# A change to a kernel

A Trainium2 kernel in raw Bass. Each change is traced through the code before it is run; then its result is given, and at the end why.

## The inputs

From the reference program:

~~~python
D_MODEL = 1024
BATCH = 1
SEQ = 1024
DEPTH = 1
N_META = 16
HEAD_DIM = 64
CONF_HEADS = 8
SC_HEADS = 8
CONF_W = CONF_HEADS * HEAD_DIM
SC_W = SC_HEADS * HEAD_DIM
MIX_W = CONF_W + SC_W
PROJ_W = 2 * CONF_W + 3 * SC_W
CONF_KERNEL = 31
SC_KERNEL = 3
N_GROUPS = 4
EXPERTS_PER_GROUP = 8
N_EXPERTS = N_GROUPS * EXPERTS_PER_GROUP
TOP_K_EXPERT = 2
D_EXPERT = 512
MOE_BLOCK = 256
EPS = 1e-6
kernel_name = "hymba_conformer_shortconv_hier_moe"
_drawn_inputs = setup_inputs
def setup_inputs(seed: int = 0) -> dict:
    key = jax.random.key(seed)
    ks = jax.random.split(key, 20)
    f32 = jnp.float32
    nrm = lambda k, shape, scale: jax.random.normal(k, shape, f32) * scale
    return {
        "x": nrm(ks[0], (BATCH, SEQ, D_MODEL), 1.0),
        "meta_tokens": nrm(ks[1], (N_META, D_MODEL), 1.0),
        "norm_mix_g": 1.0 + nrm(ks[2], (DEPTH, D_MODEL), 0.02),
        "w_in": nrm(ks[3], (DEPTH, D_MODEL, PROJ_W), D_MODEL ** -0.5),
        "conf_dw_w": nrm(ks[4], (DEPTH, CONF_KERNEL, CONF_W), CONF_KERNEL ** -0.5),
        "conf_dw_b": nrm(ks[5], (DEPTH, CONF_W), 0.02),
        "conf_ln_g": 1.0 + nrm(ks[6], (DEPTH, CONF_W), 0.02),
        "conf_ln_b": nrm(ks[7], (DEPTH, CONF_W), 0.02),
        "sc_conv_w": nrm(ks[8], (DEPTH, SC_KERNEL, SC_W), SC_KERNEL ** -0.5),
        "w_out": nrm(ks[9], (DEPTH, MIX_W, D_MODEL), MIX_W ** -0.5),
        "norm_ffn_g": 1.0 + nrm(ks[10], (DEPTH, D_MODEL), 0.02),
        "w_router_group": nrm(ks[11], (DEPTH, D_MODEL, N_GROUPS), D_MODEL ** -0.5),
        "b_router_group": nrm(ks[12], (DEPTH, N_GROUPS), 0.01),
        "w_router_expert": nrm(ks[13], (DEPTH, D_MODEL, N_EXPERTS), D_MODEL ** -0.5),
        "b_router_expert": nrm(ks[14], (DEPTH, N_EXPERTS), 0.01),
        "w_exp_gate": nrm(ks[15], (DEPTH, N_EXPERTS, D_MODEL, D_EXPERT), D_MODEL ** -0.5),
        "w_exp_up": nrm(ks[16], (DEPTH, N_EXPERTS, D_MODEL, D_EXPERT), D_MODEL ** -0.5),
        "w_exp_down": nrm(ks[17], (DEPTH, N_EXPERTS, D_EXPERT, D_MODEL), D_EXPERT ** -0.5),
        "final_norm_g": 1.0 + nrm(ks[18], (D_MODEL,), 0.02),
    }
def setup_inputs(seed=0):
    import zlib
    import numpy as np
    out = dict(_drawn_inputs(seed))
    spreads = {}
    factors = {'conf_ln_g': 3.148,
     'conf_ln_b': 3.46,
     'norm_ffn_g': 2.668,
     'b_router_group': 5.206,
     'b_router_expert': 5.513,
     'final_norm_g': 2.913}
    for name, (base, spread) in spreads.items():
        noise = np.random.default_rng([zlib.crc32(name.encode()), seed]).standard_normal(out[name].shape)
        drawn = base * np.exp(spread * noise) if base else spread * noise
        out[name] = __import__('jax').numpy.asarray(drawn.astype(out[name].dtype))
    for name, factor in factors.items():
        out[name] = (out[name] * factor).astype(out[name].dtype)
    return out
~~~

## The kernel

This version passes the check below. Parts that the changes do not touch are left out, as marked.

~~~python
import concourse.bass as bass
from concourse import mybir
from concourse.alu_op_type import AluOpType as ALU
ACT = mybir.ActivationFunctionType
AX = mybir.AxisListType
F32 = mybir.dt.float32
F32R = mybir.dt.float32r
I32 = mybir.dt.int32
U32 = mybir.dt.uint32
P = 128
D = 1024
KD = D // P
META = 16
SEQ = 1024
NT = SEQ // P
# ... lines 16 to 18 left out
TAPS, STAPS = 31, 3
# ... lines 20 to 26 left out
NG, NEG = 4, 8
NE = NG * NEG
NL = NG + NE
# ... lines 30 to 35 stand in the diff
EPS = 1e-6
OOB = 4096
class Tally:
    def __init__(self, eng, sem):
        self.eng, self.sem, self.n, self.term = eng, sem, 0, None
    def value(self):
        return self.n if self.term is None else self.term + self.n
    def step(self, ins):
        ins.then_inc(self.sem, 1)
        self.n += 1
        self.eng.wait_ge(self.sem, self.value())
    def loop(self, i, per, first=0):
        self.saved, self.per, self.first = self.n, per, first
        self.term = (i - first) * per if first else i * per
    def end(self, trips):
# ... lines 51 to 53 left out
def trunk(nc, x, meta, w_in, chan, g_mix, w_out, g_ffn, w_rt, b_rt, w_gate, w_up, w_down, g_fin, out):
    hn_rows = nc.dram_tensor("hn_rows", (SEQ, D), F32).ap()
    y_rows = nc.dram_tensor("y_rows", (2 * SEQ, D), F32).ap()
    R1, R2, R3, R4, ST, SM = 0, 66560, 107520, 140288, 157056, 206208
    base0 = (nc.sbuf_base + 31) // 32 * 32
    def at(name, shape, dt, offset):
        return nc.alloc_sbuf_tensor_at(name, shape, dt, offset=base0 + offset)
# ... lines 61 to 78 left out
    x_sc = r("x_sc", [P, 2, D])
    g_mix_b = r("g_mix_b", [P, D])
    x_sq = r("x_sq", [P, D])
    r = Bump(R4, ST)
# ... lines 83 to 86 left out
    r = Bump(R4, ST)
    sq = r("sq", [P, 2, NJ, 512])
    wo_hi = at("wo_hi", [P, KD, D], F32R, R1)
    wo_lo = at("wo_lo", [P, KD, D], F32R, R1 + KD * D * 4)
    r = Bump(R2, R3)
    m_hi = r("m_hi", [P, 2, KD, P], F32R)
    m_lo = r("m_lo", [P, 2, KD, P], F32R)
    x_res = r("x_res", [P, 2, D])
    std = at("std", [P, 2, 512], F32, r.o)
    rstd = at("rstd", [P, 2, 512], F32, r.o + 4096)
    hn = r("hn", [P, 2, D])
    hn_t = r("hn_t", [P, KD, P])
    g_ffn_b = r("g_ffn_b", [P, D])
    r = Bump(R4, ST)
    tri = r("tri", [P, P])
    ones = r("ones", [P, P])
    tri_r = r("tri_r", [P, P], F32R)
    ones_r = r("ones_r", [P, P], F32R)
# ... lines 105 to 111 stand in the diff
    a1 = r("a1", [P, NT, NG, NEG])
    a2 = r("a2", [P, NT, NG, NEG])
    a12 = r("a12", [P, NT, NE], F32R)
    dest = r("dest", [P, NT, NE])
    prod = r("prod", [P, NT, NE])
    more = r("more", [P, 7, NE])
    b_sq = r("b_sq", [P, D])
    r = Bump(R2, R3)
    one_r = r("one_r", [P, 2 * NT, P], F32R)
    one_s = r("one_s", [P, 2 * NT, SLOTS])
    val_s = r("val_s", [P, 2 * NT, 3, SLOTS], F32R)
# ... lines 123 to 126 left out
    sel = r("sel", [P, NT, NEG])
    sel2 = r("sel2", [P, NT, NEG])
    key = r("key", [P, NT, NEG])
    o1 = r("o1", [P, NT, NEG])
    o2 = r("o2", [P, NT, NEG])
# ... lines 132 to 135 left out
    w_inv = r("w_inv", [P, SLOTS])
    dd = r("dd", [P, 2, NT])
    dd_i = r("dd_i", [P, 2, NT], I32)
    sl_i = r("sl_i", [P, 2, NT], I32)
    ro_i = r("ro_i", [P, 2, NT], I32)
    sl_f = r("sl_f", [P, 2, NT])
    ro_f = r("ro_f", [P, 2, NT])
    nblk = r("nblk", [P, NE])
# ... lines 144 to 156 stand in the diff
    x_g = r("x_g", [P, D])
    y_sb = r("y_sb", [P, D])
    hid = r("hid", [P, F])
    sil = r("sil", [P, F])
# ... lines 161 to 168 stand in the diff
    chan_sb = r("chan_sb", [P, NJ * NCH])
    logit = r("logit", [P, NT, NL])
    w_rt_sb = r("w_rt_sb", [P, KD, NL])
    b_rt_b = r("b_rt_b", [P, NL])
    stat = r("stat", [P, 3, 32])
    eps = r("eps", [P, 1])
    gidx = r("gidx", [P, SLOTS], I32)
    sidx = r("sidx", [P, SLOTS], I32)
# ... lines 177 to 183 stand in the diff
    param_in = [sem(f"param_in{i}") for i in range(5)]
    g2_in = sem("g2_in")
    g3_in = sem("g3_in")
    x_full = [sem(f"x_full{i}") for i in range(NX)]
    wi_full = [sem(f"wi_full{i}") for i in range(ROLES)]
# ... lines 189 to 195 stand in the diff
    act_own = sem("act_own")
    dve_own = sem("dve_own")
    eps_ok = sem("eps_ok")
# ... lines 199 to 221 left out
    op_done = sem("op_done")
# ... lines 223 to 233 left out
    inv_in = sem("inv_in")
    inv_out = sem("inv_out")
# ... lines 236 to 247 stand in the diff
    xt_done = sem("xt_done")
    xt_h = sem("xt_h")
    xt_l = sem("xt_l")
    sil_done = sem("sil_done")
# ... lines 252 to 264 left out
    A0C, BC, FC = 0, 9, 17
    def bank(q, b):
# ... lines 267 to 272 stand in the diff
        return slice(256 * q, 256 * q + 256)
    def split8(ap):
# ... lines 275 to 278 left out
    def _(sp):
# ... lines 280 to 284 left out
        sp.dma_start(stage[:, GL, :], w_in[GL]).then_inc(wi_full[GL], 16)
        for n in range(NX, NT + 1):
            if n == NT:
                sp.dma_start(stage[:, UU, :], w_in[UU]).then_inc(wi_full[UU], 16)
# ... lines 289 to 291 left out
        for q in (CC, VV, BB):
            sp.dma_start(stage[:, q, :], w_in[q]).then_inc(wi_full[q], 16)
        for k in range(KD - 1):
            sp.dma_start(stage[:, WO_SLOT[k], :], w_out[k * P:(k + 1) * P, :]).then_inc(wo_full[k], 16)
        sp.dma_start(w_rt_sb[:], w_rt.rearrange("(k p) n -> p k n", p=P)).then_inc(param_in[2], 16)
        sp.dma_start(b_rt_b[:], b_rt.partition_broadcast(P)).then_inc(param_in[3], 16)
        with sp.Fori(0, NJ - 1) as j:
            for q in range(ROLES):
                sp.wait_ge(wi_l, ROLES * j + q + 1)
                sp.dma_start(stage[:, q, :], w_in[bass.ds(ROLES * j + ROLES + q, 1)].rearrange("a p n -> (a p) n")).then_inc(wi_full[q], 16)
        sp.wait_ge(wi_l, ROLES * NJ)
        sp.dma_start(stage[:, WO_SLOT[7], :], w_out[7 * P:8 * P, :]).then_inc(wo_full[7], 16)
        sp.wait_ge(proj, NJ * ROLES * 3)
# ... lines 305 to 326 stand in the diff
                sp.dma_start(hn_rows[bass.ds((2 * i + par) * P, P), :], hn[:, par, :]).then_inc(hn_out[par], 16)
                sp.dma_start(x_res[:, par, :], x[bass.ds((2 * i + par + 2) * P, P), :]).then_inc(xr_full[par], 16)
# ... lines 329 to 343 stand in the diff
            for k in range(2):
                sp.dma_start(ys[:, t, k, :], y_rows[k * SEQ + t * P:k * SEQ + (t + 1) * P, :]).then_inc(ys_full[t], 16)
# ... lines 346 to 351 left out
    def _(pool):
        own = Tally(pool, pool_own)
        nc.gpsimd.memset(x_in[:, 0, :], 0.0).then_inc(meta_zero, 1)
        own.step(nc.gpsimd.memset(ident[:], 0.0))
        nc.gpsimd.affine_select(out=ident[:], in_=ident[:], compare_op=ALU.not_equal, fill=1.0, base=0,
                                pattern=[[-1, P]], channel_multiplier=1).then_inc(consts, 1)
        nc.gpsimd.memset(ones_cw[:], 1.0 / CW).then_inc(consts, 1)
        def wi_low(q, count):
            pool.wait_ge(wi_h, count)
            nc.gpsimd.tensor_tensor(wi_lo[:, q, :], stage[:, q, :], wi_hi[:, q, :].bitcast(F32), ALU.subtract).then_inc(wi_l, 1)
        with pool.Fori(0, NJ) as j:
            for q in range(ROLES):
                wi_low(q, ROLES * j + q + 1)
        for k in range(KD):
            pool.wait_ge(wo_h, k + 1)
            nc.gpsimd.tensor_tensor(wo_lo[:, k, :], stage[:, WO_SLOT[k], :], wo_hi[:, k, :].bitcast(F32),
                                    ALU.subtract).then_inc(wo_l, 1)
# ... lines 369 to 371 left out
        own.step(nc.gpsimd.affine_select(out=tri[:], in_=tri[:], compare_op=ALU.is_gt, fill=0.0, base=0,
                                         pattern=[[1, P]], channel_multiplier=-1))
        nc.gpsimd.tensor_copy(ones_r[:], ones[:]).then_inc(rconsts, 1)
# ... lines 375 to 393 stand in the diff
        def gather(g, copies):
            if not isinstance(g, int) or g:
                pool.wait_ge(xt_done, g)
            nc.gpsimd.tensor_copy(gidx_cur[:], column(gidx, g)).then_inc(idx_ok, 1)
            pool.wait_ge(idx_ok, copies)
            nc.gpsimd.indirect_dma_start(out=x_g[:], out_offset=None, in_=hn_rows,
                                         in_offset=bass.IndirectOffsetOnAxis(ap=gidx_cur[:, 0:1].bitcast(U32), axis=0),
                                         bounds_check=g + SEQ - 1, oob_is_err=False).then_inc(gathered, 16)
        def scatter(g, copies):
            if not isinstance(g, int) or g:
                pool.wait_ge(y_out, g * 16)
            nc.gpsimd.tensor_copy(sidx_cur[:], column(sidx, g)).then_inc(idx_ok, 1)
            pool.wait_ge(idx_ok, copies)
            pool.wait_ge(y_ev, g + 1)
            nc.gpsimd.indirect_dma_start(out=y_rows,
                                         out_offset=bass.IndirectOffsetOnAxis(ap=sidx_cur[:, 0:1].bitcast(U32), axis=0),
# ... lines 410 to 415 left out
        with pool.Fori(1, MAX_LAST + 1) as i:
            with pool.If(i < last):
# ... lines 418 to 423 left out
    def _(act):
        own = Tally(act, act_own)
        act.wait_ge(eps_ok, 1)
        def mean_root(src, junk_out, column, done):
# ... lines 428 to 430 left out
            nc.scalar.activation(rt, ssq, ACT.Sqrt, bias=eps[:], scale=1.0 / D).then_inc(done, 1)
# ... lines 432 to 440 left out
        def wi_split(q, full):
            act.wait_ge(wi_full[q], full)
            nc.scalar.copy(wi_hi[:, q, :], stage[:, q, :]).then_inc(wi_h, 1)
# ... lines 444 to 454 left out
        def body_a(j, split_next):
# ... lines 456 to 462 left out
            for b, (t0, n) in enumerate(BLK):
                act.wait_ge(proj, 15 * j + 6 + b + 1)
                nc.scalar.copy(c_sb[:, t0:t0 + n], bank(CC, b)[:, 0:n]).then_inc(ev_act, 1)
# ... lines 466 to 475 left out
        for k in range(KD):
            act.wait_ge(wo_full[k], 16)
            nc.scalar.copy(wo_hi[:, k, :], stage[:, WO_SLOT[k], :]).then_inc(wo_h, 1)
        def m_split(t, par):
            if not isinstance(t, int) or t >= 2:
                act.wait_ge(op_done, t - 1)
            nc.scalar.copy(m_hi[:, par], rows(t)).then_inc(mh_done, 1)
# ... lines 483 to 486 left out
        def deviation(h):
            act.wait_ge(var_done, h + 1)
            nc.scalar.activation(std[:, h, :], ps[:, 6 + h, :], ACT.Sqrt, bias=eps[:]).then_inc(std_done, 1)
# ... lines 490 to 510 left out
        def hnt_copy(t):
            act.wait_ge(hturned, t + 1)
            for b in range(2):
                ins = nc.scalar.copy(hn_t[:, 4 * b:4 * b + 4, :], split8(ps[:, 4 + b, :]))
            ins.then_inc(hnt_done, 1)
        b_root(0)
        with act.Fori(0, 3) as i:
# ... lines 518 to 522 left out
            own.end(3)
        hnt_copy(6)
        b_root(7)
        hnt_copy(7)
        act.wait_ge(exp_in, 1)
# ... lines 528 to 538 stand in the diff
                ins = nc.scalar.copy(xt_hi[:, 4 * b:4 * b + 4, :], ps[:, 4 + b, :].rearrange("p (k c) -> p k c", c=P))
            ins.then_inc(xt_h, 1)
# ... lines 541 to 598 stand in the diff
            nc.scalar.activation(stat[:, 1, FC + t:FC + t + 1], stat[:, 0, FC + t:FC + t + 1], ACT.Sqrt, bias=eps[:],
                                 scale=1.0 / D).then_inc(froot, 1)
    @block.vector
    def _(dve):
# ... lines 603 to 612 left out
        def a0_lo(n, t0, w):
            dve.wait_ge(xh_done, n + 1)
            for b in range(2):
                hi, lo = (a[:, 4 * b:4 * b + 4, t0:t0 + w] for a in (xn_hi, xn_lo))
                ins = v.tensor_tensor(lo, split8(ps[:, 4 + 2 * (n % 2) + b, :])[:, :, 0:w], hi.bitcast(F32), ALU.subtract)
# ... lines 618 to 627 left out
        def body_a(j, first, second):
# ... lines 629 to 634 left out
            def taps(lo, hi):
                y = line(0)
                for k in range(lo, hi):
                    src = a_buf[:, k:k + SEQ]
# ... lines 639 to 660 left out
            for k in range(STAPS):
                src = cv[:, META - STAPS + 1 + k:META - STAPS + 1 + k + SEQ]
# ... lines 663 to 682 left out
        def center(h):
            dve.wait_ge(mean_done, h + 1)
            for j in range(NJ):
                v.tensor_tensor(mix[:, j, half(h)], mix[:, j, half(h)], ps[:, 4 + h, :], ALU.subtract).then_inc(cent_done, 1)
# ... lines 687 to 699 left out
        def m_low(t, par):
            dve.wait_ge(mh_done, t + 1)
            v.tensor_tensor(m_lo[:, par], rows(t), m_hi[:, par].bitcast(F32), ALU.subtract).then_inc(ml_done, 1)
        def h_rows(t, par, full):
            dve.wait_ge(xr_full[par], full)
            dve.wait_ge(op_done, t + 1)
# ... lines 706 to 718 left out
        def logits(t, par):
            dve.wait_ge(rt_done, t + 1)
            o = logit[:, bass.ds(t, 1), :].rearrange("p a n -> p (a n)") if not isinstance(t, int) else logit[:, t, :]
            v.tensor_tensor(o, ps[:, 6 + par, 0:NL], b_rt_b[:], ALU.add).then_inc(lg_done, 1)
# ... lines 723 to 737 left out
        with dve.Fori(0, 2) as i:
# ... lines 739 to 744 left out
            own.end(2)
        logits(5, 1)
        h_rows(7, 1, 64)
        hn_rows_of(7, 1, 48)
# ... lines 749 to 755 stand in the diff
        def spread(ap, n):
            return ap.unsqueeze(2).broadcast_to([P, ap.shape[1], n])
# ... lines 758 to 761 left out
        v.tensor_tensor(g_sh[:], lg_g, spread(m_g, NG), ALU.subtract).then_inc(exp_in, 1)
        def first_max(src, top, n, keybuf, onehot):
            step(v.tensor_tensor(keybuf, src, spread(top, n), ALU.is_equal))
            step(v.tensor_tensor(keybuf, keybuf, over_tiles(rev[:, NEG - n:NEG]), ALU.mult))
            step(v.tensor_reduce(k_m, keybuf, AX.X, ALU.max))
            step(v.tensor_tensor(onehot, keybuf, spread(k_m, n), ALU.is_equal))
        first_max(lg_g, m_g, NG, g_key[:], g_one[:])
        one4 = g_one[:].unsqueeze(3).broadcast_to([P, NT, NG, NEG])
        step(v.tensor_tensor(a1[:], lg_e, one4, ALU.mult))
        step(v.tensor_reduce(sel[:], a1[:].rearrange("p t g e -> p t e g"), AX.X, ALU.add))
        step(v.tensor_reduce(m_1, sel[:], AX.X, ALU.max))
        first_max(sel[:], m_1, NEG, key[:], o1[:])
        step(v.scalar_tensor_tensor(out=sel2[:], in0=o1[:], scalar=-3.0e38, in1=sel[:], op0=ALU.mult, op1=ALU.add))
        step(v.tensor_reduce(m_2, sel2[:], AX.X, ALU.max))
        v.tensor_tensor(diff, m_2, m_1, ALU.subtract).then_inc(exp_in, 1)
        first_max(sel2[:], m_2, NEG, key[:], o2[:])
        for a, o in ((a1, o1), (a2, o2)):
            step(v.tensor_tensor(a[:], o[:].unsqueeze(2).broadcast_to([P, NT, NG, NEG]), one4, ALU.mult))
        flat1, flat2 = (a[:].rearrange("p t g e -> p t (g e)") for a in (a1, a2))
        v.tensor_tensor(a12[:], flat1, flat2, ALU.add).then_inc(a_ready, 1)
# ... lines 782 to 789 left out
        step(v.tensor_tensor(wk_lo[:], wk[:], wk_hi[:].bitcast(F32), ALU.subtract))
        dve.wait_ge(ranks, 1)
        step(v.tensor_tensor(more[:], over_tiles(ps[:, 6, 0:NE], 7), thr[:], ALU.is_gt))
        step(v.tensor_reduce(nblk[:], more[:].rearrange("p b e -> p e b"), AX.X, ALU.add))
        step(v.tensor_scalar(nblk[:], nblk[:], 1.0, None, ALU.add))
        step(v.tensor_tensor_scan(s_end[:], ones[:, 0:NE], nblk[:], 0.0, ALU.mult, ALU.add))
        step(v.tensor_tensor(s_beg[:], s_end[:], nblk[:], ALU.subtract))
        step(v.scalar_tensor_tensor(out=dest[:], in0=over_tiles(s_beg[:]), scalar=float(P),
                                    in1=ps[:, 7, 0:NT * NE].rearrange("p (t e) -> p t e", e=NE), op0=ALU.mult, op1=ALU.add))
        for k, a in enumerate((flat1, flat2)):
            step(v.tensor_tensor(prod[:], dest[:], a, ALU.mult))
            step(v.tensor_reduce(dd[:, k, :], prod[:], AX.X, ALU.add))
        step(v.tensor_copy(dd_i[:], dd[:]))
        step(v.tensor_scalar(sl_i[:], dd_i[:], 7, None, ALU.arith_shift_right))
        step(v.tensor_scalar(ro_i[:], dd_i[:], P - 1, None, ALU.bitwise_and))
        step(v.tensor_copy(sl_f[:], sl_i[:]))
        step(v.tensor_copy(ro_f[:], ro_i[:]))
        for k in range(2):
            a = slice(k * NT, k * NT + NT)
            v.tensor_tensor(one_r[:, a, :], over_tiles(iota_r[:]), spread(ro_f[:, k, :], P), ALU.is_equal).then_inc(inv_in, 1)
            v.tensor_tensor(one_s[:, a, :], over_tiles(iota_s[:]), spread(sl_f[:, k, :], SLOTS), ALU.is_equal).then_inc(inv_in, 1)
            dve.wait_ge(inv_in, 5 * k + 2)
# ... lines 812 to 832 stand in the diff
                ins = v.tensor_tensor(xt_lo[:, 4 * b:4 * b + 4, :], split8(ps[:, 4 + b, :]),
                                      xt_hi[:, 4 * b:4 * b + 4, :].bitcast(F32), ALU.subtract)
            ins.then_inc(xt_l, 1)
# ... lines 836 to 882 stand in the diff
            v.scalar_tensor_tensor(out=ys[:, t, 1, :], in0=ys[:, t, 0, :], scalar=stat[:, 2, FC + t:FC + t + 1],
                                   in1=g_fin_b[:], op0=ALU.mult, op1=ALU.mult).then_inc(o_done, 1)
        dve.wait_ge(g3_in, 16)
        for t in range(NT):
            dve.wait_ge(ys_full[t], 32)
            step(v.tensor_tensor(split8(ys[:, t, 0, :]), rows(t), split8(ys[:, t, 0, :]), ALU.add))
            v.tensor_tensor(ys[:, t, 0, :], ys[:, t, 0, :], ys[:, t, 1, :], ALU.add).then_inc(z_done, 1)
# ... lines 890 to 894 left out
    def _(pe):
        mm = nc.tensor.matmul
        def three(o, s_hi, s_lo, m_hi_, m_lo_, start, stop):
            mm(o, s_hi, m_hi_, start=start, stop=False)
            mm(o, s_hi, m_lo_, start=False, stop=False)
            return mm(o, s_lo, m_hi_, start=False, stop=stop)
        pe.wait_ge(consts, 2)
        def turn(src, banks, step_k):
            for k in range(KD):
                ins = nc.tensor.transpose(ps[:, banks + k // 4, (k % 4) * P:(k % 4 + 1) * P],
                                          src[:, k:D:KD] if step_k else src[:, k * P:(k + 1) * P], ident[:])
# ... lines 906 to 960 left out
        def out_proj(t, par):
# ... lines 962 to 964 left out
            for b in range(2):
                for k in range(KD):
                    ins = three(ps[:, 2 * par + b, :], m_hi[:, par, k, :], m_lo[:, par, k, :],
                                wo_hi[:, k, 512 * b:512 * b + 512], wo_lo[:, k, 512 * b:512 * b + 512], k == 0, k == KD - 1)
            ins.then_inc(op_done, 1)
        def turn_h(t, par):
            pe.wait_ge(hn_done, t + 1)
            if not isinstance(t, int) or t >= 1:
                pe.wait_ge(hnt_done, t)
            turn(hn[:, par, :], 4, False).then_inc(hturned, 1)
        def router(t, par):
            pe.wait_ge(hnt_done, t + 1)
            for k in range(KD):
                ins = mm(ps[:, 6 + par, 0:NL], hn_t[:, k, :], w_rt_sb[:, k, :], start=k == 0, stop=k == KD - 1)
            ins.then_inc(rt_done, 1)
        pe.wait_ge(wo_l, KD)
# ... lines 981 to 984 left out
        with pe.Fori(0, 3) as i:
            for k in range(2):
                out_proj(2 * i + 2 + k, k)
                router(2 * i + k, k)
                turn_h(2 * i + 1 + k, 1 - k)
# ... lines 990 to 996 stand in the diff
        mm(ps[:, 7, 0:NT * NE], tri_r[:], a12[:].rearrange("p t e -> p (t e)"), start=True, stop=False)
        for t in range(NT - 1):
            ins = mm(ps[:, 7, (t + 1) * NE:NT * NE].rearrange("p (t e) -> p t e", e=NE), ones_r[:],
                     a12[:, t, :].unsqueeze(1).broadcast_to([P, NT - 1 - t, NE]), start=False, stop=t == NT - 2)
        ins.then_inc(ranks, 1)
        for a in range(2 * NT):
            if a % NT == 0:
                pe.wait_ge(inv_in, 5 * (a // NT) + 5)
            ins = mm(ps[:, 6, 0:3 * SLOTS], one_r[:, a, :], val_s[:, a].rearrange("p k s -> p (k s)"),
# ... lines 1006 to 1014 stand in the diff
        def turn_hid(s):
            pe.wait_ge(hid_done, s + 1)
# ... lines 1017 to 1063 stand in the diff
           final_norm_g):
    import numpy as np
    import concourse.bacc as bacc
# ... lines 1067 to 1071 left out
    parts = a["w_in"][0].reshape(KD, P, 5, NJ, P)[:, :, [1, 0, 3, 4, 2]]
    w_in_l = np.ascontiguousarray(parts.transpose(3, 2, 1, 0, 4)).reshape(NJ * ROLES, P, KD * P)
    chan = np.concatenate([a["cw"][0], a["cb"], a["lg"], a["lb"], a["sw"][0]], axis=0)
    chan = np.ascontiguousarray(chan.reshape(NCH, NJ, P).transpose(2, 1, 0)).reshape(P, NJ * NCH)
    arrays = {
# ... lines 1077 to 1080 left out
        "w_gate": a["wg"][0], "w_up": a["wu"][0], "w_down": a["wd"][0], "g_fin": a["g_fin"],
# ... lines 1082 to 1085 left out
    args.append(nc.dram_tensor("out_0", (SEQ, D), F32, kind="ExternalOutput").ap())
    trunk(nc, *args)
    r = run_bass_kernel_spmd(nc, [{f"in_{k}": v for k, v in arrays.items()}], core_ids=[0])
    return r.results[0]["out_0"].reshape(1, SEQ, D)
~~~

## The check

Each version is built for the chip and then run in the instruction-level simulator with its race detector on. The run must end, and the outputs must be finite and agree with the reference within bounds. A version can fail by a data race, a semaphore race, a deadlock, NaN or inf, wrong values, a read of memory that it has not written, or a refusal by the build. The simulator fills memory that was never written with NaN and refuses most reads of bytes that still belong to an earlier tile.

## Change 1, to the kernel above

~~~diff
--- before.py
+++ after.py
@@ -30,6 +30,8 @@
 F = 512
 KF = F // P
 GUC, DNC = 8, 4
+NC = GUC + DNC
+RING = 6
 MAXB = 2 * SEQ // P
 MAX_LAST = NE + MAXB - 2
 SLOTS = MAX_LAST + 4
@@ -105,7 +107,6 @@
     iota_r = r("iota_r", [P, P])
     iota_s = r("iota_s", [P, SLOTS])
     part = r("part", [P, 1])
-    part1 = r("part1", [P, 1])
     rev = r("rev", [P, NEG])
     thr = r("thr", [P, 7, NE])
     asg_id = r("asg_id", [P, 2, NT])
@@ -144,13 +145,11 @@
     s_end = r("s_end", [P, NE])
     s_beg = r("s_beg", [P, NE])
     junk = r("junk", [P, NE])
-    tab = r("tab", [P, 3])
-    gu_hi = at("gu_hi", [P, GUC, D], F32R, R1)
-    gu_lo = at("gu_lo", [P, GUC, D], F32R, R1 + GUC * D * 4)
-    dn_hi = at("dn_hi", [P, DNC, D], F32R, R2)
-    dn_lo = at("dn_lo", [P, DNC, D], F32R, R2 + DNC * D * 4)
-    xt_hi = at("xt_hi", [P, KD, P], F32R, R2 + 2 * DNC * D * 4)
-    xt_lo = at("xt_lo", [P, KD, P], F32R, R2 + 2 * DNC * D * 4 + D * 4)
+    tab = r("tab", [P, 1])
+    raw = at("raw", [P, ST // 4 + NC * D], F32, R1)
+    ring = [at(f"ring{i}", [P, 2, D], F32R, R1 + NC * D * 4 + 8 * D * i if i < 2 else R2 + 8 * D * (i - 2)) for i in range(RING)]
+    xt_hi = at("xt_hi", [P, KD, P], F32R, R2 + 8 * D * (RING - 2))
+    xt_lo = at("xt_lo", [P, KD, P], F32R, R2 + 8 * D * (RING - 2) + D * 4)
     r = Bump(R4, ST)
     ht_hi = r("ht_hi", [P, KF, P], F32R)
     ht_lo = r("ht_lo", [P, KF, P], F32R)
@@ -161,8 +160,8 @@
     r = Bump(R1, R3)
     ys = r("ys", [P, NT, 2, D])
     f_sq = r("f_sq", [P, D])
-    g_fin_b = at("g_fin_b", [P, D], F32, R2 + 2 * DNC * D * 4)
-    stage = at("stage", [P, GUC + DNC, D], F32, ST)
+    g_fin_b = at("g_fin_b", [P, D], F32, R2 + 8 * D * (RING - 2))
+    stage = at("stage", [P, NC, D], F32, ST)
     r = Bump(SM, SM + 6624)
     ident = r("ident", [P, P])
     ones_cw = r("ones_cw", [P, P])
@@ -177,7 +176,9 @@
     wgt = r("wgt", [P, SLOTS])
     gidx_cur = r("gidx_cur", [P, 1], I32)
     sidx_cur = r("sidx_cur", [P, 1], I32)
-    slot_tab = r("slot_tab", [1, 3 * SLOTS + 1], I32)
+    slot_expert = r("slot_expert", [1, SLOTS], I32)
+    slot_even = r("slot_even", [1, SLOTS], I32)
+    expert_last = r("expert_last", [1, NE], I32)
     ps = nc.alloc_psum_tensor("ps", [P, 8, 512], F32)
     def sem(name):
         return nc.alloc_semaphore(name)
@@ -189,7 +190,7 @@
     wo_full = [sem(f"wo_full{i}") for i in range(KD)]
     xr_full = [sem(f"xr_full{i}") for i in range(2)]
     hn_out = [sem(f"hn_out{i}") for i in range(2)]
-    st_full = [sem(f"st_full{i}") for i in range(GUC + DNC)]
+    st_full = [sem(f"st_full{i}") for i in range(NC)]
     consts = sem("consts")
     rconsts = sem("rconsts")
     pool_own = sem("pool_own")
@@ -236,12 +237,9 @@
     tab_in = sem("tab_in")
     tab_out = sem("tab_out")
     tables = sem("tables")
-    gu_h = sem("gu_h")
-    gu_l = sem("gu_l")
-    dn_h = sem("dn_h")
-    dn_l = sem("dn_l")
-    gu_used = sem("gu_used")
-    dn_used = sem("dn_used")
+    part_h = sem("part_h")
+    part_l = sem("part_l")
+    used = sem("used")
     idx_ok = sem("idx_ok")
     xg_zero = sem("xg_zero")
     gathered = sem("gathered")
@@ -267,6 +265,11 @@
         return ps[:, (3 * q + b) % 8, :]
     def rows(t):
         return mix[:, :, bass.ds(t * P, P)] if not isinstance(t, int) else mix[:, :, t * P:(t + 1) * P]
+    def raw_chunk(even, c):
+        if isinstance(even, int):
+            o = even * (ST // 4) + c * D
+            return raw[:, o:o + D]
+        return raw[:, bass.ds(even * (ST // 4) + c * D, D)]
     def half(h):
         return slice(512 * h, 512 * h + 512)
     def quarter(q):
@@ -305,22 +308,21 @@
         sp.dma_start(g_ffn_b[:], g_ffn.partition_broadcast(P)).then_inc(g2_in, 16)
         for t in range(2):
             sp.dma_start(x_res[:, t, :], x[t * P:(t + 1) * P, :]).then_inc(xr_full[t], 16)
-        def load_expert(e, first, n, waits):
-            for c in range(first, first + n):
-                if waits is not None:
-                    s, v = waits
-                    sp.wait_ge(s, v + (c - first) + 1)
-                if c < GUC:
-                    src, q = (w_up if c % 2 else w_gate), c // 2
-                    ap = src[e].rearrange("(p k) f -> p (k f)", k=KD)[:, q * D:(q + 1) * D] if isinstance(e, int) else \
-                        src[bass.ds(e, 1)].rearrange("a (p k) f -> (a p) (k f)", k=KD)[:, q * D:(q + 1) * D]
-                else:
-                    q = c - GUC
-                    ap = w_down[e].rearrange("(p k) d -> p (k d)", k=KF)[:, q * D:(q + 1) * D] if isinstance(e, int) else \
-                        w_down[bass.ds(e, 1)].rearrange("a (p k) d -> (a p) (k d)", k=KF)[:, q * D:(q + 1) * D]
-                sp.dma_start(stage[:, c, :], ap).then_inc(st_full[c], 16)
+        def load_chunk(e, c, even):
+            if c < GUC:
+                src, k, q = (w_up if c % 2 else w_gate), KD, c // 2
+            else:
+                src, k, q = w_down, KF, c - GUC
+            if isinstance(e, int):
+                ap = src[e].rearrange("(p k) f -> p (k f)", k=k)
+            else:
+                ap = src[bass.ds(e, 1)].rearrange("a (p k) f -> (a p) (k f)", k=k)
+            if not isinstance(e, int) or e:
+                sp.wait_ge(st_full[c], e * 16)
+            sp.dma_start(raw_chunk(even, c), ap[:, q * D:(q + 1) * D]).then_inc(st_full[c], 16)
         sp.wait_ge(wo_l, KD)
-        load_expert(0, 0, GUC + DNC, None)
+        for c in range(NC):
+            load_chunk(0, c, 1)
         with sp.Fori(0, 3) as i:
             for par in range(2):
                 sp.wait_ge(hn_done, 2 * i + par + 1)
@@ -329,15 +331,35 @@
         for t in (6, 7):
             sp.wait_ge(hn_done, t + 1)
             sp.dma_start(hn_rows[t * P:(t + 1) * P, :], hn[:, t % 2, :]).then_inc(hn_out[t % 2], 16)
-        load_expert(1, 0, GUC, (gu_l, 0))
-        with sp.Fori(0, NE - 2) as e:
-            load_expert(e + 2, 0, GUC, (gu_l, e * GUC + GUC))
-            load_expert(e + 1, GUC, DNC, (dn_l, e * DNC))
-        load_expert(NE - 1, GUC, DNC, (dn_l, DNC * (NE - 2)))
+        sp.wait_ge(op_done, NT)
+        for c in range(NC):
+            load_chunk(1, c, 0)
         sp.wait_ge(tables, 1)
-        last = sp.value_load(slot_tab[0:1, 3 * SLOTS:3 * SLOTS + 1], min_val=NE - 1, max_val=MAX_LAST)
+        def last_slot(e):
+            return sp.value_load(expert_last[0:1, bass.ds(e, 1)] if not isinstance(e, int) else expert_last[0:1, e:e + 1],
+                                 min_val=0, max_val=MAX_LAST)
+        def load_gate_up(e, even):
+            slot = last_slot(e - 2)
+            for c in range(GUC):
+                sp.wait_ge(part_l, slot * NC + c + 1)
+                load_chunk(e, c, even)
+        def load_down(e, even):
+            slot = last_slot(e - 2)
+            for c in range(GUC, NC):
+                sp.wait_ge(part_l, slot * NC + NC + c + 1)
+                load_chunk(e, c, even)
+        load_gate_up(2, 1)
+        with sp.Fori(0, (NE - 4) // 2) as i:
+            load_gate_up(2 * i + 3, 0)
+            load_down(2 * i + 2, 1)
+            load_gate_up(2 * i + 4, 1)
+            load_down(2 * i + 3, 0)
+        load_gate_up(NE - 1, 0)
+        load_down(NE - 2, 1)
+        load_down(NE - 1, 0)
+        last = sp.value_load(expert_last[0:1, NE - 1:NE], min_val=NE - 1, max_val=MAX_LAST)
         sp.wait_ge(xt_l, last + 2)
-        sp.wait_ge(gu_used, last * GUC + GUC)
+        sp.wait_ge(used, last * NC + GUC - DNC)
         sp.dma_start(g_fin_b[:], g_fin.partition_broadcast(P)).then_inc(g3_in, 16)
         sp.wait_ge(y_out, last * 16 + 16)
         for t in range(NT):
@@ -375,19 +397,16 @@
         nc.gpsimd.tensor_copy(tri_r[:], tri[:]).then_inc(rconsts, 1)
         for ap, pattern, base, cm in (
                 (iota_r[:], [[1, P]], 0, 0), (iota_s[:], [[1, SLOTS]], 0, 0), (part[:], [[0, 1]], 0, 1),
-                (part1[:], [[0, 1]], 1, 1), (rev[:], [[-1, NEG]], NEG, 0), (thr[:], [[P, 7], [0, NE]], P, 0),
+                (rev[:], [[-1, NEG]], NEG, 0), (thr[:], [[P, 7], [0, NE]], P, 0),
                 (asg_id[:], [[SEQ, 2], [P, NT]], -OOB, 1)):
             nc.gpsimd.iota(ap, pattern=pattern, base=base, channel_multiplier=cm,
                            allow_small_or_imprecise_dtypes=True).then_inc(rconsts, 1)
-        for c in range(GUC):
-            pool.wait_ge(gu_h, c + 1)
-            nc.gpsimd.tensor_tensor(gu_lo[:, c, :], stage[:, c, :], gu_hi[:, c, :].bitcast(F32), ALU.subtract).then_inc(gu_l, 1)
         for h in range(2):
             pool.wait_ge(hn_out[h], 16 * NT // 2)
         pool.wait_ge(inv_in, 10)
         nc.gpsimd.memset(x_g[:], 0.0).then_inc(xg_zero, 1)
         pool.wait_ge(tables, 1)
-        last = pool.value_load(slot_tab[0:1, 3 * SLOTS:3 * SLOTS + 1], min_val=NE - 1, max_val=MAX_LAST)
+        last = pool.value_load(expert_last[0:1, NE - 1:NE], min_val=NE - 1, max_val=MAX_LAST)
         pool.wait_ge(xg_zero, 1)
         def column(table, g):
             return table[:, g:g + 1] if isinstance(g, int) else table[:, bass.ds(g, 1)]
@@ -528,11 +547,11 @@
         nc.scalar.activation(g_ex[:], g_sh[:], ACT.Exp).then_inc(exp_out, 1)
         act.wait_ge(exp_in, 2)
         nc.scalar.activation(vec[:, 5, :], vec[:, 4, :], ACT.Exp).then_inc(exp_out, 1)
-        def gu_split(e1, c, used):
-            if used is not None:
-                act.wait_ge(gu_used, used + c + 1)
-            act.wait_ge(st_full[c], e1 * 16 + 16)
-            nc.scalar.copy(gu_hi[:, c, :], stage[:, c, :]).then_inc(gu_h, 1)
+        def split(n, place, c, e, even):
+            if not isinstance(n, int) or n >= RING:
+                act.wait_ge(used, n - RING + 1)
+            act.wait_ge(st_full[c], e * 16 + 16)
+            nc.scalar.copy(ring[place % RING][:, 0, :], raw_chunk(even, c)).then_inc(part_h, 1)
         def xt_copy(count):
             act.wait_ge(xt_done, count)
             for b in range(2):
@@ -541,58 +560,56 @@
         def ht_copy(s):
             act.wait_ge(ht_done, s + 1)
             nc.scalar.copy(ht_hi[:], ps[:, 6, :].rearrange("p (k c) -> p k c", c=P)).then_inc(ht_h, 1)
-        def y_copy(s, copies):
-            act.wait_ge(dn_used, s * DNC + DNC)
+        def y_copy(s, count, copies):
+            act.wait_ge(used, count)
             act.wait_ge(idx_ok, copies)
             for n in range(2):
                 ins = nc.scalar.activation(y_sb[:, 512 * n:512 * n + 512], ps[:, 2 + n, :], ACT.Copy,
                                            scale=wgt[:, bass.ds(s, 1)])
             ins.then_inc(y_ev, 1)
         act.wait_ge(op_done, NT)
-        for c in range(GUC):
-            gu_split(0, c, None)
+        split(0, 0, 0, 0, 1)
+        split(1, 1, 1, 0, 1)
         act.wait_ge(tables, 1)
-        last = act.value_load(slot_tab[0:1, 3 * SLOTS:3 * SLOTS + 1], min_val=NE - 1, max_val=MAX_LAST)
-        def body_c(s, first_step):
-            g = 0 if first_step else s + 1
-            e = act.value_load(slot_tab[0:1, bass.ds(g, 1)], min_val=0, max_val=NE - 1) if not first_step else 0
-            beg = act.value_load(slot_tab[0:1, bass.ds(g + SLOTS, 1)], min_val=0, max_val=1) if not first_step else 1
-            end = act.value_load(slot_tab[0:1, bass.ds(g + 2 * SLOTS, 1)] if not first_step else
-                                 slot_tab[0:1, 2 * SLOTS:2 * SLOTS + 1], min_val=0, max_val=1)
-            with act.If(end > 0):
-                for c in range(GUC):
-                    gu_split(e + 1, c, g * GUC)
-                    if c == 3 and not first_step:
-                        ht_copy(s)
-            with act.Else():
-                if not first_step:
-                    ht_copy(s)
-                else:
-                    act.wait_ge(gu_used, 1)
-            act.wait_ge(gu_used, g * GUC + GUC)
-            nc.scalar.activation(sil[:], ps[:, 0, :], ACT.Silu).then_inc(sil_done, 1)
-            xt_copy(g + 2)
-            def dn_split():
-                for c in range(DNC):
-                    if not first_step:
-                        act.wait_ge(dn_used, s * DNC + c + 1)
-                    act.wait_ge(st_full[GUC + c], e * 16 + 16)
-                    nc.scalar.copy(dn_hi[:, c, :], stage[:, GUC + c, :]).then_inc(dn_h, 1)
-            if first_step:
-                dn_split()
-            else:
-                with act.If(beg > 0):
-                    dn_split()
-                y_copy(s, 2 * s + 5)
+        last = act.value_load(expert_last[0:1, NE - 1:NE], min_val=NE - 1, max_val=MAX_LAST)
+        def expert_of(g):
+            e, even = (t[0:1, bass.ds(g, 1)] if not isinstance(g, int) else t[0:1, g:g + 1] for t in (slot_expert, slot_even))
+            return act.value_load(e, min_val=0, max_val=NE - 1), act.value_load(even, min_val=0, max_val=1)
         xt_copy(1)
-        body_c(None, True)
+        for c in range(2, GUC):
+            split(c, c, c, 0, 1)
+        act.wait_ge(used, GUC)
+        nc.scalar.activation(sil[:], ps[:, 0, :], ACT.Silu).then_inc(sil_done, 1)
+        xt_copy(2)
+        after = expert_of(1)
+        for c in range(2):
+            split(GUC + c, 2 + c, c, *after)
         with act.Fori(0, MAX_LAST + 1) as s:
             with act.If(s < last):
-                body_c(s, False)
+                now, before, after = expert_of(s + 1), expert_of(s), expert_of(s + 2)
+                n = s * NC + GUC
+                for c in range(2, GUC):
+                    if c == 6:
+                        ht_copy(s)
+                    split(n + c, 2 + c, c, *now)
+                act.wait_ge(used, n + GUC)
+                nc.scalar.activation(sil[:], ps[:, 0, :], ACT.Silu).then_inc(sil_done, 1)
+                xt_copy(s + 3)
+                for c in range(GUC, NC):
+                    split(n + c, 2 + c, c, *before)
+                with act.If(s + 1 < last):
+                    for c in range(2):
+                        split(n + NC + c, 2 + c, c, *after)
+                with act.Else():
+                    for c in range(2):
+                        split(n + NC + c, 2 + c, GUC + c, *now)
+                y_copy(s, n + NC, 2 * s + 5)
             with act.Else():
                 with act.If(s < last + 1):
                     ht_copy(s)
-                    y_copy(s, 2 * s + 4)
+                    for c in range(2, DNC):
+                        split(s * NC + GUC + c, 2 + c, GUC + c, NE - 1, 0)
+                    y_copy(s, s * NC + NC, 2 * s + 4)
         for t in range(NT):
             act.wait_ge(z_done, t + 1)
             own.step(nc.scalar.activation(f_sq[:], ys[:, t, 0, :], ACT.Square, accum_out=stat[:, 0, FC + t:FC + t + 1]))
@@ -749,7 +766,7 @@
         logits(6, 0)
         logits(7, 1)
         dve.wait_ge(lg_done, NT)
-        dve.wait_ge(rconsts, 9)
+        dve.wait_ge(rconsts, 8)
         step = own.step
         lg_g = logit[:, :, 0:NG]
         lg_e = logit[:, :, NG:NL].rearrange("p t (g e) -> p t g e", g=NG)
@@ -812,21 +829,20 @@
             for i, value in enumerate((asg_id[:], wk_hi[:].bitcast(F32), wk_lo[:].bitcast(F32))):
                 v.tensor_tensor(val_s[:, a, i, :], one_s[:, a, :], spread(value[:, k, :], SLOTS), ALU.mult).then_inc(inv_in, 1)
         step(v.tensor_scalar(junk[:], s_end[:], part[:], 0.0, ALU.is_le, ALU.add, accum_out=tab[:, 0:1]))
-        step(v.tensor_scalar(junk[:], s_beg[:], part[:], 0.0, ALU.is_equal, ALU.add, accum_out=tab[:, 1:2]))
-        step(v.tensor_scalar(junk[:, 0:NE - 1], s_end[:, 0:NE - 1], part1[:], 0.0, ALU.is_equal, ALU.add, accum_out=tab[:, 2:3]))
-        step(v.tensor_scalar(tab[:, 0:1], tab[:, 0:1], float(NE - 1), None, ALU.min))
-        v.tensor_scalar(slot_tab[0:1, 3 * SLOTS:3 * SLOTS + 1], s_end[0:1, NE - 1:NE], -1.0, None, ALU.add).then_inc(tab_in, 1)
+        v.tensor_scalar(tab[:, 0:1], tab[:, 0:1], float(NE - 1), None, ALU.min).then_inc(tab_in, 1)
+        step(v.tensor_scalar(expert_last[:], s_end[0:1, :], -1.0, None, ALU.add))
         dve.wait_ge(inv_out, 1)
         step(v.tensor_scalar(sidx[:], ps[:, 6, 0:SLOTS], float(OOB), None, ALU.add))
         step(v.tensor_scalar(gidx[:], sidx[:], OOB + SEQ - 1, None, ALU.bitwise_and))
         step(v.tensor_copy(w_inv[:], ps[:, 6, SLOTS:2 * SLOTS]))
         step(v.tensor_tensor(wgt[:], ps[:, 6, 2 * SLOTS:3 * SLOTS], w_inv[:], ALU.add))
         dve.wait_ge(tab_out, 1)
-        v.tensor_copy(slot_tab[0:1, 0:3 * SLOTS].rearrange("p (k s) -> p k s", s=SLOTS),
-                      ps[0:1, 5, 0:3 * P].rearrange("p (k s) -> p k s", s=P)[:, :, 0:SLOTS]).then_inc(tables, 1)
-        def gu_low(e1, c):
-            dve.wait_ge(gu_h, e1 * GUC + c + 1)
-            v.tensor_tensor(gu_lo[:, c, :], stage[:, c, :], gu_hi[:, c, :].bitcast(F32), ALU.subtract).then_inc(gu_l, 1)
+        step(v.tensor_copy(slot_expert[:], ps[0:1, 5, 0:SLOTS]))
+        v.tensor_scalar(slot_even[:], slot_expert[:], 1, 1, ALU.bitwise_and, ALU.bitwise_xor).then_inc(tables, 1)
+        def low(n, place, c, even, inc=1):
+            dve.wait_ge(part_h, n + 1)
+            r_ = ring[place % RING]
+            v.tensor_tensor(r_[:, 1, :], raw_chunk(even, c), r_[:, 0, :].bitcast(F32), ALU.subtract).then_inc(part_l, inc)
         def xt_low(count):
             dve.wait_ge(xt_h, count)
             for b in range(2):
@@ -836,47 +852,38 @@
         def ht_low(s):
             dve.wait_ge(ht_h, s + 1)
             v.tensor_tensor(ht_lo[:], split8(ps[:, 6, :]), ht_hi[:].bitcast(F32), ALU.subtract).then_inc(ht_l, 1)
-        dve.wait_ge(gu_l, GUC)
         dve.wait_ge(tables, 1)
-        last = dve.value_load(slot_tab[0:1, 3 * SLOTS:3 * SLOTS + 1], min_val=NE - 1, max_val=MAX_LAST)
-        def body_c(s, first_step):
-            g = 0 if first_step else s + 1
-            e = dve.value_load(slot_tab[0:1, bass.ds(g, 1)], min_val=0, max_val=NE - 1) if not first_step else 0
-            beg = dve.value_load(slot_tab[0:1, bass.ds(g + SLOTS, 1)], min_val=0, max_val=1) if not first_step else 1
-            end = dve.value_load(slot_tab[0:1, bass.ds(g + 2 * SLOTS, 1)] if not first_step else
-                                 slot_tab[0:1, 2 * SLOTS:2 * SLOTS + 1], min_val=0, max_val=1)
-            with dve.If(end > 0):
-                for c in range(GUC):
-                    gu_low(e + 1, c)
-                    if c == 3 and not first_step:
-                        ht_low(s)
-            with dve.Else():
-                if not first_step:
-                    ht_low(s)
-                else:
-                    dve.wait_ge(gu_used, 1)
+        last = dve.value_load(expert_last[0:1, NE - 1:NE], min_val=NE - 1, max_val=MAX_LAST)
+        def even_of(g):
+            return dve.value_load(slot_even[0:1, bass.ds(g, 1)], min_val=0, max_val=1)
+        def hidden(g):
             dve.wait_ge(sil_done, g + 1)
             v.tensor_tensor(hid[:], ps[:, 1, :], sil[:], ALU.mult).then_inc(hid_done, 1)
-            xt_low(g + 2)
-            def dn_low():
-                for c in range(DNC):
-                    dve.wait_ge(dn_h, e * DNC + c + 1)
-                    v.tensor_tensor(dn_lo[:, c, :], stage[:, GUC + c, :], dn_hi[:, c, :].bitcast(F32),
-                                    ALU.subtract).then_inc(dn_l, 1)
-            if first_step:
-                dn_low()
-            else:
-                with dve.If(beg > 0):
-                    dn_low()
-                dve.nop()
+        low(0, 0, 0, 1)
+        low(1, 1, 1, 1)
         xt_low(1)
-        body_c(None, True)
+        for c in range(2, GUC):
+            low(c, c, c, 1, 1 + DNC if c == GUC - 1 else 1)
+        hidden(0)
+        xt_low(2)
         with dve.Fori(0, MAX_LAST + 1) as s:
             with dve.If(s < last):
-                body_c(s, False)
+                now, before = even_of(s + 1), even_of(s)
+                n = s * NC + GUC
+                for c in range(GUC):
+                    if c == 6:
+                        ht_low(s)
+                    low(n + c, 2 + c, c, now)
+                hidden(s + 1)
+                xt_low(s + 3)
+                for c in range(GUC, NC):
+                    low(n + c, 2 + c, c, before)
             with dve.Else():
                 with dve.If(s < last + 1):
-                    ht_low(s)
+                    for c in range(DNC):
+                        if c == 2:
+                            ht_low(s)
+                        low(s * NC + GUC + c, 2 + c, GUC + c, 0)
         def f_out(t):
             dve.wait_ge(froot, t + 1)
             step(v.reciprocal(stat[:, 2, FC + t:FC + t + 1], stat[:, 1, FC + t:FC + t + 1]))
@@ -990,7 +997,7 @@
         router(6, 0)
         turn_h(7, 1)
         router(7, 1)
-        pe.wait_ge(rconsts, 9)
+        pe.wait_ge(rconsts, 8)
         pe.wait_ge(a_ready, 1)
         for t in range(NT):
             mm(ps[:, 6, 0:NE], ones_r[:], a12[:, t, :], start=t == 0, stop=t == NT - 1)
@@ -1006,9 +1013,7 @@
                      start=a == 0, stop=a == 2 * NT - 1)
         ins.then_inc(inv_out, 1)
         pe.wait_ge(tab_in, 1)
-        for k in range(3):
-            ins = mm(ps[0:1, 5, k * P:(k + 1) * P], tab[:, k:k + 1], ident[:], start=True, stop=True)
-        ins.then_inc(tab_out, 1)
+        mm(ps[0:1, 5, 0:P], tab[:], ident[:], start=True, stop=True).then_inc(tab_out, 1)
         def turn_x(count):
             pe.wait_ge(gathered, count * 16)
             turn(x_g[:], 4, True).then_inc(xt_done, 1)
@@ -1017,47 +1022,46 @@
             for k in range(KF):
                 ins = nc.tensor.transpose(ps[:, 6, k * P:(k + 1) * P], hid[:, k:F:KF], ident[:])
             ins.then_inc(ht_done, 1)
-        def gate_up(g, e, middle):
+        def gate_up(g, place, middle):
             pe.wait_ge(xt_l, g + 1)
             if middle is not None:
                 pe.wait_ge(hid_done, middle + 1)
             for c in range(GUC):
-                pe.wait_ge(gu_l, e * GUC + c + 1)
+                pe.wait_ge(part_l, g * NC + c + 1)
+                r_ = ring[(place + c) % RING]
                 for kk in range(2):
                     k = 2 * (c // 2) + kk
                     cols = slice(512 * kk, 512 * kk + 512)
-                    ins = three(ps[:, c % 2, :], xt_hi[:, k, :], xt_lo[:, k, :], gu_hi[:, c, cols], gu_lo[:, c, cols],
+                    ins = three(ps[:, c % 2, :], xt_hi[:, k, :], xt_lo[:, k, :], r_[:, 0, cols], r_[:, 1, cols],
                                 k == 0, k == KD - 1)
-                ins.then_inc(gu_used, 1)
+                ins.then_inc(used, 1)
                 if c == 3 and middle is not None:
                     turn_hid(middle)
-        def down(s, e):
+        def down(s, count, place):
             pe.wait_ge(ht_l, s + 1)
             for c in range(DNC):
-                pe.wait_ge(dn_l, e * DNC + c + 1)
+                pe.wait_ge(part_l, count + c + 1)
+                r_ = ring[(place + c) % RING]
                 for n in range(2):
                     cols = slice(512 * n, 512 * n + 512)
-                    ins = three(ps[:, 2 + n, :], ht_hi[:, c, :], ht_lo[:, c, :], dn_hi[:, c, cols], dn_lo[:, c, cols],
+                    ins = three(ps[:, 2 + n, :], ht_hi[:, c, :], ht_lo[:, c, :], r_[:, 0, cols], r_[:, 1, cols],
                                 c == 0, c == DNC - 1)
-                ins.then_inc(dn_used, 1)
+                ins.then_inc(used, 1)
         pe.wait_ge(tables, 1)
-        last = pe.value_load(slot_tab[0:1, 3 * SLOTS:3 * SLOTS + 1], min_val=NE - 1, max_val=MAX_LAST)
+        last = pe.value_load(expert_last[0:1, NE - 1:NE], min_val=NE - 1, max_val=MAX_LAST)
         turn_x(1)
         gate_up(0, 0, None)
-        pe.wait_ge(xt_l, 1)
         turn_x(2)
         with pe.Fori(0, MAX_LAST + 1) as s:
             with pe.If(s < last):
-                e = pe.value_load(slot_tab[0:1, bass.ds(s + 1, 1)], min_val=0, max_val=NE - 1)
-                e_before = pe.value_load(slot_tab[0:1, bass.ds(s, 1)], min_val=0, max_val=NE - 1)
-                gate_up(s + 1, e, s)
+                gate_up(s + 1, 2, s)
                 pe.wait_ge(xt_l, s + 2)
                 turn_x(s + 3)
-                down(s, e_before)
+                down(s, s * NC + NC + GUC, 2 + GUC)
             with pe.Else():
                 with pe.If(s < last + 1):
                     turn_hid(s)
-                    down(s, NE - 1)
+                    down(s, s * NC + NC, 2)
     block_cm.__exit__(None, None, None)
 def kernel(x, meta_tokens, norm_mix_g, w_in, conf_dw_w, conf_dw_b, conf_ln_g, conf_ln_b, sc_conv_w, w_out, norm_ffn_g,
            w_router_group, b_router_group, w_router_expert, b_router_expert, w_exp_gate, w_exp_up, w_exp_down,
~~~

### Trace

1. Hunks, in order.
- `NC` = 12, `RING` = 6. `part1` removed, `tab` becomes [P,1].
- `gu_*`/`dn_*` give way to `raw` (F32, at R1, 39264+12288 elements wide) and six `ring` tiles; `xt_hi`, `xt_lo`, `g_fin_b` are re-expressed.
- `slot_tab` becomes `slot_expert`, `slot_even`, `expert_last`.
- Six semaphores become `part_h`, `part_l`, `used`.
- `raw_chunk` picks R1 (even=0) or ST (even=1).
- SP: `load_chunk`, two expert buffers, waits on `part_l` via `expert_last`.
- Pool: one iota and the `gu_lo` loop removed.
- ACT: `split` into the ring for every slot. DVE: `rconsts` 8, tables, `low`, `hidden`.
- PE: `rconsts` 8, one table matmul, `gate_up`/`down` read the ring.

2. Addresses. `raw` spans 51552×4 = 206208 bytes, ending at SM. The even=0 buffer is 0..49152; even=1 starts at 39264×4 = 157056 = ST, the bytes of `stage`. ring0/1 cover 49152..65536, under R2 = 66560. ring2..5 cover 66560..99328; `xt_hi`/`xt_lo` follow to 107520 = R3, their old offset 32768. SM grows from 3·50+1 = 151 words to 50+50+32 = 132 (MAXB 16, MAX_LAST 46, SLOTS 50), but loses nothing.

3. Early overwrites. Expert 0 goes to ST after `wo_l, KD`, when Pool has finished with `stage`. Expert 1 goes over `wo_hi`/`wo_lo` after `sp.wait_ge(op_done, NT)`. ACT writes ring0/1 (in `wo_lo`) after `act.wait_ge(op_done, NT)`. Rings 2..5 overlay `one_r`, `val_s` and the phase-B tiles; the first write is split 2, after `act.wait_ge(tables, 1)`, which follows `inv_out` and `tab_out`. DVE lows follow `dve.wait_ge(tables, 1)`. `rconsts`: two copies plus six iotas make 8.

4. Sequence and counters. Chunk order n: gu(0) = 0..7, then per trip s: gu(s+1) = 12s+8..12s+15, down(s) = 12s+16..12s+19; last trip down = 12s+8..12s+11. `part_h` and `used` after chunk n equal n+1. `part_l` gets 5 at n=7, so it reads n+5 afterwards. gate_up(g) waits 12g+c+1: for g=1, c=0, n=8 gives 13. down(0) waits 21+c: n=16 gives 21. Final down waits 12s+13: n=12s+8 gives 12s+13. All agree. No wait falls on 8..11 except gate_up(0) c=7 at 8, met by the jump 7→12.

5. Ring places. n mod 6 for n=12s+8+c is (2+c) mod 6, used by ACT, DVE and `gate_up(s+1, 2, s)`. down: (10+c) mod 6 on all three. Look-ahead `split(n+NC+c, 2+c, …)` has n=12s+20+c, place 2+c. Final down: place 2, 3 from the Else branch, 4, 5 from `range(2, DNC)`. Reuse is closed by `act.wait_ge(used, n - RING + 1)`; the DVE write of the low half follows through `part_h`.

6. Deadlock in trip s? ACT splits c=2..5 need `used` 12s+5..12s+8, all from before this trip's gate_up (trip 0: 5..8 from gu(0)). `ht_copy(s)` needs PE's `turn_hid` after c=3, which needs DVE lows 0..3, issued before `ht_low` at c==6. PE c=4,5 need lows 4,5, also before it. Down splits need `used` 12s+11..14, look-ahead 12s+15,16: gate_up only. `y_copy` waits 12s+20, the end of down(s). Last trip: DVE lows 0,1 were split earlier; `ht_low` waits ACT `ht_copy`, which precedes splits 2,3. No cycle here.

7. SP against ACT. For expert e, L = last slot of e−2. Gate/up load waits `part_l` 12L+c+1, the low of gu(L) chunk c; down load waits 12L+12+c+1 with c=8..11, i.e. 12L+21.., the low of down(L). Low follows ACT's read via `part_h`, so the buffer is free. For L=0, c=7 the value 8 is met by the jump. SP order: gu(3) needs gu(last(1)) low, which needs only expert 1 and earlier downs of 0, already loaded. down(2) follows. With one slot each: ACT runs gu(1), down(0), gu(2), down(1), gu(3); SP issues gu2, gu3, dn2, gu4, dn3; gu4 needs gu(2) low, dn2 needs down(0) low. down(2) is consumed after gu(3). Order is consistent. Loop i=13 loads gu29, dn28, gu30, dn29; tail gu31, dn30, dn31. `sp.wait_ge(st_full[c], e*16)` keeps one DMA per semaphore in flight, which ACT's waits for 16e+16 need here, since by the Trainium skill's "DMA: Bandwidth & Descriptors" two DMAs on one semaphore can fill each other's count. Is ACT's `st_full` wait 16e+16 exact? A later load of chunk c for e+1 may raise it, but value 16e+16 is reached only by e's DMA, as e+1 issues after it.

8. Tables. `tab` column counts `s_end <= p`, clamped to 31; slot indices reach s+2 ≤ last+1 ≤ 47 < 50. `slot_even` = (e&1)^1: expert 31 gives 0, matching the literal 0 in the last trip. `expert_last[:]` is written before `tables` with a step. Both ops of the `slot_even` instruction are bitwise on I32. `last` ≥ 31, so the prologue's `expert_of(1)` is a real slot.

9. PSUM banks with dropped waits. Bank 0 rewrite by gate_up(s+1): `hid_done` s+1 follows Silu. Banks 4,5: `turn_x(2)` lost `xt_l, 1`, but gate_up(0) waits `xt_l` 1. `xt_copy(g+2)` overwriting `xt_hi` follows `used` n+GUC. Bank 6: `turn_hid(s)` against `ht_low(s−1)`: down(s−1) waited `ht_l`. `ht_hi` rewrite in `ht_copy(s)`: `y_copy(s−1)` waited for down(s−1) to finish. Banks 2,3: down(s) with start=True against `y_copy(s−1)`: before the last trip, down waits `part_l` of splits that ACT issues after `y_copy(s−1)`; ScalarE is strict FIFO by "PSUM — Partial Sum Buffer", though issue order alone is not completion; a chain through `ht_h` existed likewise, in the last trip too, with many instructions and waits between. `sil` rewrite: Silu(g+1) waits `used`, whose gate_up waited `hid_done`. Bank 5 table read precedes `tables`, which PE waits.

10. Tail. `g_fin_b` over `xt_hi`: `used` ≥ 12·last+4 is the end of gu(last) (n=12(last−1)+15, +1). `ys` over `raw` and rings: `y_out` 16·last+16 follows final `y_copy`, which waits `used` 12·last+12, after all lows. SP's loads were consumed by then.

11. New operand forms. ACT and DVE read `raw` at a register offset `even*39264 + c*D`, element-aligned, max end 51552, inside the tensor. ACT holds six loaded values in the loop; register limits are not visible and the Trainium skill does not say. `raw` (F32) overlaps F32R tensors by address, but matmuls read only `ring`, written by engine casts. Each `raw` chunk is DMA-written under that name before it is read. `step(expert_last)` after the unstepped `tab` min touches different memory. `sp.value_load` follows `tables`.

12. Weighing. Counters, places and orders agree on first, middle and last trips; no certain fault appears. The riskiest new access is the SP reload of a `raw` chunk, closed by `sp.wait_ge(part_l, slot * NC + c + 1)` and its down counterpart; next the ring reuse, closed by the `used` wait. Residual risk lies in register use at build and in the detector's handling of register-offset reads. The forecast is a pass.

Verdict before the run: it passes the check (chance of passing: 66 in 100).

### Result

The version passed the check.

## Why change 1 passed

A near version read memory that it had not written, or went out of bounds:

~~~text
RuntimeError: Attempt to read data for sbuf tensor raw_119 (id: 76) accessed memory that's potentially conflicting with
  - stage_odd_118 (line 62, 
~~~

From that version to this one (the hunks that bear on the fault; 2 others are left out):

~~~diff
--- before.py
+++ after.py
@@ -147,5 +147,4 @@
     junk = r("junk", [P, NE])
     tab = r("tab", [P, 1])
-    stage_odd = at("stage_odd", [P, NC, D], F32, R1)
     raw = at("raw", [P, ST // 4 + NC * D], F32, R1)
     ring = [at(f"ring{i}", [P, 2, D], F32R, R1 + NC * D * 4 + 8 * D * i if i < 2 else R2 + 8 * D * (i - 2)) for i in range(RING)]
@@ -267,4 +266,9 @@
     def rows(t):
         return mix[:, :, bass.ds(t * P, P)] if not isinstance(t, int) else mix[:, :, t * P:(t + 1) * P]
+    def raw_chunk(even, c):
+        if isinstance(even, int):
+            o = even * (ST // 4) + c * D
+            return raw[:, o:o + D]
+        return raw[:, bass.ds(even * (ST // 4) + c * D, D)]
     def half(h):
         return slice(512 * h, 512 * h + 512)
@@ -316,8 +320,8 @@
             if not isinstance(e, int) or e:
                 sp.wait_ge(st_full[c], e * 16)
-            sp.dma_start(place[:, c, :], ap[:, q * D:(q + 1) * D]).then_inc(st_full[c], 16)
+            sp.dma_start(raw_chunk(even, c), ap[:, q * D:(q + 1) * D]).then_inc(st_full[c], 16)
         sp.wait_ge(wo_l, KD)
         for c in range(NC):
-            load_chunk(0, c, stage)
+            load_chunk(0, c, 1)
         with sp.Fori(0, 3) as i:
             for par in range(2):
@@ -330,28 +334,28 @@
         sp.wait_ge(op_done, NT)
         for c in range(NC):
-            load_chunk(1, c, stage_odd)
+            load_chunk(1, c, 0)
         sp.wait_ge(tables, 1)
         def last_slot(e):
             return sp.value_load(expert_last[0:1, bass.ds(e, 1)] if not isinstance(e, int) else expert_last[0:1, e:e + 1],
                                  min_val=0, max_val=MAX_LAST)
-        def load_gate_up(e, place):
+        def load_gate_up(e, even):
             slot = last_slot(e - 2)
             for c in range(GUC):
                 sp.wait_ge(part_l, slot * NC + c + 1)
-                load_chunk(e, c, place)
-        def load_down(e, place):
+                load_chunk(e, c, even)
+        def load_down(e, even):
             slot = last_slot(e - 2)
             for c in range(GUC, NC):
                 sp.wait_ge(part_l, slot * NC + NC + c + 1)
-                load_chunk(e, c, place)
-        load_gate_up(2, stage)
+                load_chunk(e, c, even)
+        load_gate_up(2, 1)
         with sp.Fori(0, (NE - 4) // 2) as i:
-            load_gate_up(2 * i + 3, stage_odd)
-            load_down(2 * i + 2, stage)
-            load_gate_up(2 * i + 4, stage)
-            load_down(2 * i + 3, stage_odd)
-        load_gate_up(NE - 1, stage_odd)
-        load_down(NE - 2, stage)
-        load_down(NE - 1, stage_odd)
+            load_gate_up(2 * i + 3, 0)
+            load_down(2 * i + 2, 1)
+            load_gate_up(2 * i + 4, 1)
+            load_down(2 * i + 3, 0)
+        load_gate_up(NE - 1, 0)
+        load_down(NE - 2, 1)
+        load_down(NE - 1, 0)
         last = sp.value_load(expert_last[0:1, NE - 1:NE], min_val=NE - 1, max_val=MAX_LAST)
         sp.wait_ge(xt_l, last + 2)
@@ -544,13 +548,9 @@
         act.wait_ge(exp_in, 2)
         nc.scalar.activation(vec[:, 5, :], vec[:, 4, :], ACT.Exp).then_inc(exp_out, 1)
-        def source(even, c):
-            if isinstance(even, int):
-                return (stage if even else stage_odd)[:, c, :]
-            return raw[:, bass.ds(even * (ST // 4) + c * D, D)]
         def split(n, place, c, e, even):
             if not isinstance(n, int) or n >= RING:
                 act.wait_ge(used, n - RING + 1)
             act.wait_ge(st_full[c], e * 16 + 16)
-            nc.scalar.copy(ring[place % RING][:, 0, :], source(even, c)).then_inc(part_h, 1)
+            nc.scalar.copy(ring[place % RING][:, 0, :], raw_chunk(even, c)).then_inc(part_h, 1)
         def xt_copy(count):
             act.wait_ge(xt_done, count)
~~~

The change keeps two expert buffers, one at R1 and one at ST, and inside the slot loop picks between them by the loaded value `even`. A run-time offset needs one tensor over both, so ACT and DVE read `raw[:, bass.ds(even * (ST // 4) + c * D, D)]`.

The deciding rule is the simulator's and comes from the message: most reads through one tensor are refused while the bytes belong to another tensor. In the near version SP's DMAs wrote `place[:, c, :]`, that is `stage` or `stage_odd`, while `source` read `raw` whenever `even` was a register. The message names that pair, `raw_119` against `stage_odd_118`. The first such read is likely ACT's `split(GUC + c, 2 + c, c, *after)` for slot 1, at offset 0 if that slot holds expert 1.

The passing version writes with `sp.dma_start(raw_chunk(even, c), ...)` and reads through the same helper, so each chunk is written under `raw` before it is read. `raw` still overlaps `stage` and `wo_hi`; `sp.wait_ge(wo_l, KD)` and `sp.wait_ge(op_done, NT)` order those first loads.

The addresses are equal in both versions: 39264 × 4 = 157056 = ST, and offset 0 is R1. The near version would likely read the right bytes on a chip; not run.

The trace in hindsight. The forecast was right. Step 11 decided it: "Each `raw` chunk is DMA-written under that name before it is read", though step 12 ranked the reload wait above it. Step 2 is false in "SM grows from 3·50+1 = 151 words to … 132": the tables shrink by 19 words. Step 4 is false in "No wait falls on 8..11 except gate_up(0) c=7": SP's `slot * NC + c + 1` is also 8 for slot 0, c=7, as step 7 notes. Step 11 is false in "matmuls read only `ring`": `gate_up` also reads `xt_hi` and `xt_lo`, and `down` reads `ht_hi` and `ht_lo`, which lie inside `raw`'s span too; engines write these as well, so its conclusion stands. Step 9 closed banks 2,3 loosely, on "many instructions and waits between"; step 3's count of two `rconsts` copies assumes the left-out lines add none. The run settles register use and register-offset reads for the build and simulator only.

To carry over. When a change reads overlapping SBUF buffers through one wide tensor at a run-time offset, check that the DMA that fills those bytes writes them through that same tensor, since the simulator refuses most reads of bytes last written through another tensor.
